# A change to a kernel

A Trainium2 kernel in Tile. Each change is traced through the code before it is run; then its result is given, and at the end why.

## The inputs

From the reference program:

~~~python
D_MODEL = 1024
BATCH = 1
SEQ = 256
DEPTH = 2
N_A_LAYERS = DEPTH // 2
N_B_LAYERS = DEPTH - N_A_LAYERS
N_DENSE_LAYERS = (DEPTH + 1) // 2
N_MOE_LAYERS = DEPTH // 2
SB_HEADS = 16
SB_HEAD_DIM = D_MODEL // SB_HEADS
DIFF_HEADS = 8
DIFF_HEAD_DIM = D_MODEL // (2 * DIFF_HEADS)
DIFF_V_DIM = 2 * DIFF_HEAD_DIM
LAMBDA_INIT_STD = 0.1
ROPE_THETA = 500000.0
ROPE_DIM = DIFF_HEAD_DIM // 4
D_FF_DENSE = 2816
N_EXPERTS = 8
TOP_K = 2
D_FF_EXPERT = 3584
BLOCK = 128
RMS_EPS = 1e-5
kernel_name = "yoco_stickbreaking_diffattn_moe_trunk"
_drawn_inputs = setup_inputs
def setup_inputs(seed: int = 0) -> dict:
    key = jax.random.key(seed)
    ks = jax.random.split(key, 24)
    f32 = jnp.float32
    D = D_MODEL
    def w(k, shape, fan_in):
        return jax.random.normal(k, shape, f32) * (fan_in ** -0.5)
    def gain(k, shape):
        return 1.0 + 0.02 * jax.random.normal(k, shape, f32)
    kv_width = 2 * DIFF_HEADS * DIFF_HEAD_DIM + DIFF_HEADS * DIFF_V_DIM
    return {
        "x": jax.random.normal(ks[0], (BATCH, SEQ, D), f32),
        "sb_norm_g": gain(ks[1], (N_A_LAYERS, D)),
        "sb_w_qkv": w(ks[2], (N_A_LAYERS, D, 3 * SB_HEADS * SB_HEAD_DIM), D),
        "sb_w_o": w(ks[3], (N_A_LAYERS, SB_HEADS * SB_HEAD_DIM, D), SB_HEADS * SB_HEAD_DIM),
        "kv_norm_g": gain(ks[4], (D,)),
        "diff_w_kv": w(ks[5], (D, kv_width), D),
        "diff_norm_g": gain(ks[6], (N_B_LAYERS, D)),
        "diff_w_q": w(ks[7], (N_B_LAYERS, D, 2 * DIFF_HEADS * DIFF_HEAD_DIM), D),
        "diff_lambda_q1": LAMBDA_INIT_STD * jax.random.normal(ks[8], (N_B_LAYERS, DIFF_HEAD_DIM), f32),
        "diff_lambda_k1": LAMBDA_INIT_STD * jax.random.normal(ks[9], (N_B_LAYERS, DIFF_HEAD_DIM), f32),
        "diff_lambda_q2": LAMBDA_INIT_STD * jax.random.normal(ks[10], (N_B_LAYERS, DIFF_HEAD_DIM), f32),
        "diff_lambda_k2": LAMBDA_INIT_STD * jax.random.normal(ks[11], (N_B_LAYERS, DIFF_HEAD_DIM), f32),
        "diff_subln_g": gain(ks[12], (N_B_LAYERS, DIFF_V_DIM)),
        "diff_w_o": w(ks[13], (N_B_LAYERS, DIFF_HEADS * DIFF_V_DIM, D), DIFF_HEADS * DIFF_V_DIM),
        "ffn_norm_g": gain(ks[14], (DEPTH, D)),
        "dense_w_gate_up": w(ks[15], (N_DENSE_LAYERS, D, 2 * D_FF_DENSE), D),
        "dense_w_down": w(ks[16], (N_DENSE_LAYERS, D_FF_DENSE, D), D_FF_DENSE),
        "moe_w_router": w(ks[17], (N_MOE_LAYERS, D, N_EXPERTS), D),
        "moe_w_gate_up": w(ks[18], (N_MOE_LAYERS, N_EXPERTS, D, 2 * D_FF_EXPERT), D),
        "moe_w_down": w(ks[19], (N_MOE_LAYERS, N_EXPERTS, D_FF_EXPERT, D), D_FF_EXPERT),
        "final_norm_g": gain(ks[20], (D,)),
    }
def setup_inputs(seed=0):
    import zlib
    import numpy as np
    out = dict(_drawn_inputs(seed))
    spreads = {}
    factors = {'diff_norm_g': 2.787,
     'diff_lambda_k1': 8.0,
     'diff_lambda_q2': 8.0,
     'final_norm_g': 8.721,
     'diff_subln_g': 3.769}
    for name, (base, spread) in spreads.items():
        noise = np.random.default_rng([zlib.crc32(name.encode()), seed]).standard_normal(out[name].shape)
        drawn = base * np.exp(spread * noise) if base else spread * noise
        out[name] = __import__('jax').numpy.asarray(drawn.astype(out[name].dtype))
    for name, factor in factors.items():
        out[name] = (out[name] * factor).astype(out[name].dtype)
    return out
~~~

## The kernel

This version passes the check below. Parts that the changes do not touch are left out, as marked.

~~~python
import math
from contextlib import ExitStack
import numpy as np
import concourse.bass as bass
import concourse.tile as tile
from concourse import mybir
from concourse._compat import with_exitstack
F32 = mybir.dt.float32
F32R = mybir.dt.float32r
I32 = mybir.dt.int32
AF = mybir.ActivationFunctionType
ALU = mybir.AluOpType
AX = mybir.AxisListType
PSUM = bass.MemoryType.PSUM
D = 1024
S = 256
FF = 2816
NE = 8
# ... lines 19 to 31 left out
def make_consts():
    c = np.zeros((128, N_CONST), np.float32)
    def put(name, a):
        lo, w = _COLS[name]
# ... lines 36 to 53 left out
class Clockwork:
    def __init__(self):
        self.now, self.n, self.due = 0, 0, []
    def later(self, steps, fn, *a):
        self.at(self.now + steps, fn, *a)
    def at(self, step, fn, *a):
        self.due.append((step, self.n, fn, a))
        self.n += 1
    def tick(self):
        self.now += 1
        ready = sorted(x[:2] + (k,) for k, x in enumerate(self.due) if x[0] <= self.now)
        for _, n, _ in ready:
            k = next(k for k, x in enumerate(self.due) if x[1] == n)
            _, _, fn, a = self.due.pop(k)
            fn(*a)
    def flush(self):
        while self.due:
            self.tick()
class Stream:
    def __init__(self, nc, raws, parts, items):
        self.nc, self.raws, self.parts, self.items = nc, raws, parts, items
        self.raw, self.split = {}, {}
# ... lines 76 to 82 left out
            t = self.raws.tile([128, ap.shape[1], ap.shape[2]], F32, name="raw")
# ... lines 84 to 86 left out
    def _split(self):
# ... lines 88 to 90 left out
        if by_column:
            b //= 2
            src = t[:, :, half * b:(half + 1) * b]
        else:
            a //= 2
            src = t[:, half * a:(half + 1) * a]
        hi = self.parts.tile([128, a, b], F32R, name="w_hi")
        lo = self.parts.tile([128, a, b], F32R, name="w_lo")
        self.nc.scalar.copy(hi, src)
        self.nc.vector.tensor_tensor(lo, src, hi.bitcast(F32), op=ALU.subtract)
# ... lines 101 to 111 left out
def trunk(ctx: ExitStack, tc: tile.TileContext, a, cst, out, dbg=None):
    nc = tc.nc
    dbg = dbg or {}
    ctx.enter_context(tc.manual_schedule())
    consts = ctx.enter_context(tc.tile_pool(name="consts", bufs=1))
    raws = ctx.enter_context(tc.tile_pool(name="raws", bufs=RAW_BUFS))
    parts = ctx.enter_context(tc.tile_pool(name="parts", bufs=SPLIT_BUFS))
    work = Clockwork()
    def up(w, col, width=512):
# ... lines 121 to 137 left out
    for part, g in ((0, 0), (1, 0), (0, 1), (1, 1), (2, 0), (2, 1)):
        items += up(wqkv, part * D + g * 512)
# ... lines 140 to 146 left out
    for g in range(2):
        items += up(wq, g * 512) + up(wkv, g * 512)
    for g in range(2):
        items += up(wkv, D + g * 512)
    items += o_loads(wo_b)
    def moe_items():
        r = []
        order = [(e, f) for e in range(NE) for f in range(0, FE, 512)]
        for k in range(len(order) + 1):
            if k < len(order):
                e, f = order[k]
                r += up(egu[e], f) + up(egu[e], FE + f)
            if k:
                e, f = order[k - 1]
                r += down(ed[e], f, 512, False)
        return r
    items += moe_items()
    h = consts.tile([128, 2, D], F32)
    C = consts.tile([128, N_CONST], F32)
# ... lines 166 to 177 stand in the diff
    def const(name):
        lo, w = _COLS[name]
        return C[:, lo:lo + w]
    ident = const("ident")
    nc.vector.memset(grow, 0.0)
    nc.vector.memset(grow0, 0.0)
# ... lines 184 to 190 stand in the diff
    W.start(1)
    nc.sync.dma_start(h[:, :, 512:], x_in[:, :, 512:])
    W.start(2)
# ... lines 194 to 199 stand in the diff
    nc.scalar.preload_act_table_set("natural_log_exp_and_others")
    nc.gpsimd.dma_start(wr, a["moe_w_router"][0].rearrange("(c p) e -> p c e", p=128))
    def late_consts():
        p = zt()
# ... lines 204 to 212 stand in the diff
        nc.vector.tensor_scalar(m[:, :n], ss, 1.0 / width, EPS, op0=ALU.mult, op1=ALU.add)
        nc.gpsimd.tensor_tensor(dst, m[:, :n], half_neg[:, :n], op=ALU.pow)
    def new_ss():
        return rms.tile([128, 2, 2], F32, name="ss")
    def squares(ss, n):
        for t in range(2):
            sq = rms.tile([128, 512], F32, name="sq", bufs=1)
            nc.scalar.activation(sq, h[:, t, n * 512:(n + 1) * 512], AF.Square, accum_out=ss[:, n, t:t + 1])
    def finish_scale(ss, r, rq=None):
        nc.vector.tensor_tensor(ss[:, 0], ss[:, 0], ss[:, 1], op=ALU.add)
        rsqrt(r, ss[:, 0], 2, D)
        if rq is not None:
            nc.vector.tensor_scalar(rq, r, 0.125, None, op0=ALU.mult)
    def new_r():
        return rms.tile([128, 2], F32, name="r"), rms.tile([128, 2], F32, name="rq")
    mm = ctx.enter_context(tc.tile_pool(name="mm", bufs=4, space=PSUM))
    zp = ctx.enter_context(tc.tile_pool(name="z", bufs=3, space=PSUM))
    op = ctx.enter_context(tc.tile_pool(name="o", bufs=1, space=PSUM))
    def zt():
        return zp.tile([128, 512], F32, name="z")
    def mt():
        return mm.tile([128, 512], F32, name="mm")
# ... lines 235 to 238 left out
    def split_t(ps, src, dsts, c0, scale):
        p = ps()
        pv = p.rearrange("p (c n) -> p c n", c=2)
        for c in range(2):
            for t in range(2):
                nc.tensor.transpose(pv[:, c, t * 128:(t + 1) * 128], src(t, c), ident)
        for hi, lo, g in dsts:
# ... lines 246 to 249 left out
            for c in range(2):
                col = gcol[:, g + scale * c:g + scale * c + 1]
# ... lines 252 to 262 left out
    def project(mm, xh, xl, width=512, nsub=4):
        ps = [mm.tile([128, 512], F32, name="mm") for _ in range(2)]
        a_n = 8 // nsub
        for s in range(nsub):
            wh, wl = W.next()
            for t in range(2):
                for k in range(a_n):
                    c = a_n * s + k
                    mm3(ps[t][:, :width], xh[:, c, t * 128:(t + 1) * 128], xl[:, c, t * 128:(t + 1) * 128],
                        wh[:, k], wl[:, k], c == 0, c == 7)
                work.tick()
        return ps
# ... lines 275 to 281 left out
    def transpose_later(dsts, half):
        for q in range(2):
            work.later(2 + q, transpose_q, zt, dsts, 2 * half + q)
    def out_project(oh, ol, ready, between):
        ps = {(n, t): mt() for n in range(2) for t in range(2)}
        def products(n, t, c, wh, wl):
            mm3(ps[n, t], oh[:, c, t * 128:(t + 1) * 128], ol[:, c, t * 128:(t + 1) * 128], wh, wl, c == 0, c == 7)
        for pair in range(4):
            while pair not in ready:
                work.tick()
            for s in range(2):
                wh, wl = W.next()
                for t in range(2):
                    for j in range(2):
                        if pair < 3:
                            products(j, t, 2 * pair + s, wh[:, 0, j * 512:(j + 1) * 512], wl[:, 0, j * 512:(j + 1) * 512])
                        else:
                            products(s, t, 6 + j, wh[:, j], wl[:, j])
                    work.tick()
                if pair == 3:
                    for t in range(2):
                        hs = h[:, t, s * 512:(s + 1) * 512]
                        nc.vector.tensor_tensor(hs, ps[s, t], hs, op=ALU.add)
                    between(s)
    xtp = ctx.enter_context(tc.tile_pool(name="xt", bufs=2))
    def new_xt():
        return (xtp.tile([128, 8, S], F32R, name="x_hi"), xtp.tile([128, 8, S], F32R, name="x_lo"))
    with ExitStack() as st:
        qk = st.enter_context(tc.tile_pool(name="qk_a", bufs=2))
        sc = st.enter_context(tc.tile_pool(name="sc_a", bufs=2))
# ... lines 312 to 319 left out
        ss = new_ss()
# ... lines 321 to 323 left out
        work.later(6, late_consts)
        oh, ol = new_xt()
        def lambdas():
            v = rms.tile([128, 512], F32, name="sq", bufs=1)
            for k, n in enumerate(["q1", "k1", "q2", "k2"]):
                nc.gpsimd.dma_start(v[:, 64 * k:64 * k + 64], a[f"diff_lambda_{n}"].to_broadcast([128, 64]))
            def finish_lambdas():
                for k in range(2):
                    nc.vector.scalar_tensor_tensor(v[:, 256:320], v[:, 128 * k:128 * k + 64], 1.0,
                                                   v[:, 128 * k + 64:128 * k + 128], op0=ALU.mult, op1=ALU.mult,
                                                   accum_out=lam[:, k:k + 1])
                nc.scalar.activation(lam[:, :2], lam[:, :2], AF.Exp)
                nc.vector.tensor_tensor(lam[:, 2:3], lam[:, 1:2], lam[:, 0:1], op=ALU.subtract)
                nc.vector.tensor_scalar(lam[:, 3:4], lam[:, 2:3], -LAMBDA_INIT, None, op0=ALU.add)
            work.later(12, finish_lambdas)
        work.later(7, lambdas)
        def to_heads(ps, scale, eng, dst):
            nat = qk.tile([128, 2, 512], F32, name="nat", bufs=1)
            for t in range(2):
                if eng == "act":
                    nc.scalar.activation(nat[:, t], ps[t], AF.Copy, scale=scale[:, t:t + 1])
                else:
                    nc.vector.tensor_scalar(nat[:, t], ps[t], scale[:, t:t + 1], None, op0=ALU.mult)
            for t in range(2):
                work.later(2 + t, to_t, nat, dst, t)
        def sb_heads(g, qT, kT, v, first, from_values):
            ws, zs, sps = {}, {}, {}
            ob = {}
            def scores(i):
                pr, r0 = i // 2, 64 * (i % 2)
                z = zs[i] = zt()
                q_, k_ = qT[r0:r0 + 64, pr], kT[r0:r0 + 64, pr]
                nc.tensor.matmul(z.rearrange("p (a b) -> p a b", b=256)[:, :, :128], k_[:, :128],
                                 q_.rearrange("p (a b) -> p a b", b=128), start=True, stop=False,
# ... lines 358 to 364 stand in the diff
                nc.scalar.activation(e, e, AF.Ln, bias=1.0)
                sp = sps[i] = sc.tile([128, 384], F32, name="sp")
                nc.vector.scalar_tensor_tensor(sp, z[:, :384], 0.0, e, op0=ALU.max, op1=ALU.add)
            def weights(i):
                z, sp = zs.pop(i), sps.pop(i)
                nc.tensor.matmul(z[:, :384], const("neg_tri"), sp, start=False, stop=False, skip_group_check=True)
                nc.tensor.matmul(z[:, 256:384], const("neg_one"), sp[:, 128:256], start=False, stop=True,
                                 skip_group_check=True)
                w = ws[i] = qk.tile([128, 384], F32, name="w", bufs=9)
                nc.scalar.activation(w, z[:, :384], AF.Exp)
            def values(i):
                w = ws.pop(i)
                if i % 4 == 0:
                    ob[i // 4] = op.tile([128, 512], F32, name="o")
                o = ob[i // 4].rearrange("p (t n) -> p t n", t=2)
                c, d = slice(i * 64, (i + 1) * 64), slice(i % 4 * 64, i % 4 * 64 + 64)
                nc.tensor.matmul(o[:, 0, d], w[:, :128], v[:, 0, c], start=i % 4 == 0, stop=True,
                                 skip_group_check=True)
                nc.tensor.matmul(o[:, 1, d], w[:, 256:384], v[:, 0, c], start=False, stop=False,
                                 skip_group_check=True)
                nc.tensor.matmul(o[:, 1, d], w[:, 128:256], v[:, 1, c], start=False, stop=True,
                                 skip_group_check=True)
            def finish(q):
                nat = qk.tile([128, 2, 256], F32, name="on")
                o = ob.pop(q).rearrange("p (t n) -> p t n", t=2)
                nc.scalar.copy(nat[:, 0], o[:, 0])
                nc.vector.tensor_copy(nat[:, 1], o[:, 1])
                def turn():
                    split_t(tp_a, lambda t, c: nat[:, t, c * 128:(c + 1) * 128], [(oh, ol, None)], 4 * g + 2 * q, 0)
                    o_ready.add(2 * g + q)
                work.later(1, turn)
# ... lines 396 to 404 left out
        o_ready = set()
# ... lines 406 to 409 left out
        for g in range(2):
            qT = qk.tile([128, 4, S], F32, name="qT")
            kT = qk.tile([128, 4, S], F32, name="kT")
# ... lines 413 to 420 left out
        ss = new_ss()
# ... lines 422 to 429 left out
    with ExitStack() as st:
        fb = st.enter_context(tc.tile_pool(name="f_sb", bufs=2))
        r, _ = new_r()
        work.later(6, finish_scale, ss, r)
        hts = {}
        def dense_down(k, after):
            ht, hl = hts.pop(k)
            n_c = f_chunks[k][1] // 128
            for n in range(2):
                ps = [mm.tile([128, 512], F32, name="mm") for _ in range(2)]
# ... lines 440 to 447 left out
                for t in range(2):
                    hs = h[:, t, n * 512:(n + 1) * 512]
                    nc.vector.tensor_tensor(hs, ps[t], hs, op=ALU.add)
                after(n)
        def turn_f(sg, ht, hl, q):
            split_t(zt, lambda t, c: sg[:, t, (2 * q + c) * 128:(2 * q + c + 1) * 128],
                    [(ht, hl, None)], 2 * q, 0)
        n_f = len(f_chunks)
        xk, xq = new_xt(), []
        ss_b = new_ss()
        def after_f(n):
            transpose_later([tuple(xq) + (24,)], n)
            work.later(4, squares, ss_b, n)
        for k in range(n_f + 1):
            if k < n_f:
                n = f_chunks[k][1]
                nsub = 4 if n == 512 else 2
                pg = project(mm, xh, xl, n, nsub)
                sg = fb.tile([128, 2, 512], F32, name="sg")
                for t in range(2):
                    nc.scalar.activation(sg[:, t, :n], pg[t][:, :n], AF.Silu, scale=r[:, t:t + 1])
                pu = project(mm, xh, xl, n, nsub)
                for t in range(2):
                    nc.vector.scalar_tensor_tensor(sg[:, t, :n], pu[t][:, :n], r[:, t:t + 1], sg[:, t, :n],
                                                   op0=ALU.mult, op1=ALU.mult)
                ht = fb.tile([128, 4, S], F32R, name="ht_hi")
                hl = fb.tile([128, 4, S], F32R, name="ht_lo")
                hts[k] = (ht, hl)
                for q in range(n // 256):
                    work.later(2 + q, turn_f, sg, ht, hl, q)
            else:
                xq.extend(new_xt())
                nc.scalar.preload_act_table(AF.Exp)
            if k:
                last = k == n_f
# ... lines 483 to 488 stand in the diff
        r, rq = new_r()
        work.later(6, finish_scale, ss_b, r, rq)
        for q in range(4):
            work.later(4 + 2 * q, transpose_q, zt, [xk + (16,)], q)
        neg_lam = lam[:, 3:4]
        oT = []
        cos4 = const("cos").rearrange("p (t o n) -> p t o n", t=2, o=1)
        sin4 = const("sin").rearrange("p (t o n) -> p t o n", t=2, o=1)
        def to_rotary(ps, scale, dst):
            nat = qk.tile([128, 2, 512], F32, name="nat", bufs=1)
            nc.scalar.activation(nat[:, 0], ps[0], AF.Copy, scale=scale[:, 0:1])
            nc.vector.tensor_scalar(nat[:, 1], ps[1], scale[:, 1:2], None, op0=ALU.mult)
            x4 = nat.rearrange("p t (n d) -> p t n d", d=64)
            rot = sc.tile([128, 2, 8, 16], F32, name="rot", bufs=1)
            nc.vector.tensor_tensor(rot[:, :, :, :8], x4[:, :, :, 8:16],
                                    sin4[:, :, :, :8].to_broadcast([128, 2, 8, 8]), op=ALU.mult)
            nc.vector.tensor_tensor(rot[:, :, :, 8:], x4[:, :, :, :8],
                                    sin4[:, :, :, 8:].to_broadcast([128, 2, 8, 8]), op=ALU.mult)
            nc.vector.tensor_tensor(x4[:, :, :, :16], x4[:, :, :, :16],
                                    cos4.to_broadcast([128, 2, 8, 16]), op=ALU.mult)
            nc.vector.tensor_tensor(x4[:, :, :, :16], x4[:, :, :, :16], rot, op=ALU.add)
            for t in range(2):
                work.later(3 + t, to_t, nat, dst, t)
        tiles = (slice(0, 128), slice(128, 384))
        def diff_heads(g, qT, kT, v, first, from_values):
            es, zs, ws, ob, wts = {}, {}, {}, {}, {}
            def scores(i, j):
                if j == 0:
                    es[i] = ([sc.tile([128, 384], F32, name=f"e{k}", bufs=4 - 2 * k) for k in range(2)],
                             sc.tile([128, 4], F32, name="m"), sc.tile([128, 4], F32, name="s"))
                e, m, s = es[i]
                z = zt()
                q_, k_ = qT[64 * j:64 * j + 64, i], kT[64 * j:64 * j + 64, i]
# ... lines 522 to 528 stand in the diff
                for t in range(2):
                    nc.vector.tensor_reduce(es[i][1][:, 2 * j + t:2 * j + t + 1], zs[i, j][:, tiles[t]], axis=AX.X,
                                            op=ALU.max, negate=True)
            def exps(i, j):
                e, m, s = es[i]
                z = zs.pop((i, j))
                for t in range(2):
                    nc.scalar.activation(e[j][:, tiles[t]], z[:, tiles[t]], AF.Exp,
                                         bias=m[:, 2 * j + t:2 * j + t + 1], accum_out=s[:, 2 * j + t:2 * j + t + 1])
            def weights(i):
                e, _, s = es.pop(i)
                c = sc.tile([128, 4], F32, name="c")
                nc.vector.reciprocal(c, s)
                nc.vector.tensor_scalar(c[:, 2:], c[:, 2:], neg_lam, None, op0=ALU.mult)
                for t in range(2):
                    e0, e1 = e[0][:, tiles[t]], e[1][:, tiles[t]]
                    nc.vector.tensor_scalar(e1, e1, c[:, 2 + t:3 + t], None, op0=ALU.mult)
                    nc.vector.scalar_tensor_tensor(e0, e0, c[:, t:t + 1], e1, op0=ALU.mult, op1=ALU.add)
                ws[i] = e[0]
            def turn(i):
                w = ws.pop(i)
                z = tp_b()
                for c in range(3):
                    nc.tensor.transpose(z[:, c * 128:(c + 1) * 128], w[:, c * 128:(c + 1) * 128], ident)
                wt = wts[i] = qk.tile([128, 384], F32, name="wt", bufs=5)
                nc.scalar.copy(wt, z[:, :384])
            def values(i):
                w = wts.pop(i)
# ... lines 557 to 559 left out
                c, d = slice(i * 128, (i + 1) * 128), slice(i % 2 * 128, i % 2 * 128 + 128)
                nc.tensor.matmul(o[:, 0, d], w[:, :128], v[:, 0, c], start=i % 2 == 0, stop=True,
                                 skip_group_check=True)
                nc.tensor.matmul(o[:, 1, d], w[:, 128:256], v[:, 0, c], start=False, stop=False,
                                 skip_group_check=True)
                nc.tensor.matmul(o[:, 1, d], w[:, 256:384], v[:, 1, c], start=False, stop=True,
                                 skip_group_check=True)
            def finish(q):
                nat = qk.tile([128, 2, 256], F32, name="on")
                ro = sc.tile([128, 2, 2], F32, name="ro")
                o = ob.pop(q).rearrange("p (t n) -> p t n", t=2)
                for t in range(2):
                    sq = rms.tile([128, 512], F32, name="sq", bufs=1)
                    ss = sc.tile([128, 2], F32, name="oss")
# ... lines 574 to 577 left out
                def scaled():
                    nc.vector.tensor_scalar(ro, ro, 1.0 - LAMBDA_INIT, None, op0=ALU.mult)
                    for t in range(2):
                        nc.vector.tensor_tensor(nat[:, t].rearrange("p (i d) -> p i d", d=128),
                                                o[:, t].rearrange("p (i d) -> p i d", d=128),
                                                ro[:, t, :, None].to_broadcast([128, 2, 128]), op=ALU.mult)
                def turn_o():
                    split_t(tp_b, lambda t, c: nat[:, t, c * 128:(c + 1) * 128], [(oT[0], oT[1], 32)], 4 * g + 2 * q, 0)
                    o_ready.add(2 * g + q)
                work.later(2, scaled)
                work.later(4, turn_o)
            last = 0
            for i in range(4):
                k = 3 * i
                for j in range(2):
                    work.at(first + k + j, scores, i, j)
                    work.at(first + k + j + 1, maxima, i, j)
                    work.at(first + k + j + 2, exps, i, j)
                work.at(first + k + 5, weights, i)
                work.at(first + k + 7, turn, i)
                last = max(first + k + 9, from_values + i // 2 * 4, last)
                work.at(last, values, i)
                if i % 2:
                    work.at(last + 1, finish, i // 2)
        o_ready = set()
        def tp_b():
            return mt() if work.now < base + 46 else zt()
        base = work.now
        vs = [qk.tile([128, 2, 512], F32, name="v") for _ in range(2)]
        for g in range(2):
            qT = qk.tile([128, 4, S], F32, name="qT")
            kT = qk.tile([128, 4, S], F32, name="kT")
            to_rotary(project(mm, *xq), rq, qT)
            if g:
                oT.extend(new_xt())
            to_rotary(project(mm, *xk), r, kT)
            diff_heads(g, qT, kT, vs[g], base + 23 + 15 * g, base + 42 + 8 * g)
        for v in vs:
# ... lines 616 to 727 stand in the diff
        def choose(e):
# ... lines 729 to 750 stand in the diff
        def slot_scales(e):
            x = xs[e]
            p = gt()
            s = x["s"].bitcast(F32)
            for t in range(2):
                nc.tensor.matmul(p[:, :2], s[:, t], rg[:, t, e], start=t == 0, stop=bool(t), skip_group_check=True)
            for t in range(2):
                nc.tensor.transpose(p[:, 128 * (t + 1):128 * (t + 2)], s[:, t], ident)
            nc.vector.tensor_copy(x["rg"], p[:, :2])
            nc.scalar.copy(x["st"], p[:, 128:384].rearrange("p (t n) -> p t n", t=2))
        def half_project(x):
            p = mm.tile([128, 512], F32, name="mm")
            for s in range(4):
                wh, wl = W.next()
                for k in range(2):
                    c = 2 * s + k
                    mm3(p, x["hi"][:, c], x["lo"][:, c], wh[:, k], wl[:, k], c == 0, c == 7)
                work.tick()
            return p
        def turn(k, hh):
# ... lines 771 to 776 stand in the diff
            nc.scalar.copy(hi, p)
            nc.vector.tensor_tensor(lo, p, hi.bitcast(F32), op=ALU.subtract)
        def expert_down(k):
            e, f = chunks[k]
            if f == 0:
                acc[e] = [op.tile([128, 512], F32, name="o"), zt()]
            hi, lo = hts.pop(k)
            for j in range(4):
                wh, wl = W.next()
                for n in range(2):
                    cols = slice(n * 512, (n + 1) * 512)
                    mm3(acc[e][n], hi[:, j], lo[:, j], wh[:, 0, cols], wl[:, 0, cols], f == 0 and j == 0,
                        f == FE - 512 and j == 3)
                work.tick()
        def give_back(e):
            x, ps = xs.pop(e), acc.pop(e)
            yh = eb.tile([128, D], F32R, name="ye_hi", bufs=1)
            yl = eb.tile([128, D], F32R, name="ye_lo", bufs=1)
            gate = x["rg"][:, 1:2]
            for n in range(2):
                cols = slice(n * 512, (n + 1) * 512)
                nc.scalar.activation(yh[:, cols], ps[n], AF.Copy, scale=gate)
                nc.vector.scalar_tensor_tensor(yl[:, cols], ps[n], gate, yh[:, cols].bitcast(F32), op0=ALU.mult,
                                               op1=ALU.subtract)
            def put(n, t):
                cols = slice(n * 512, (n + 1) * 512)
                p = gt()
                nc.tensor.matmul(p, x["st"][:, t], yh[:, cols], start=True, stop=False)
                nc.tensor.matmul(p, x["st"][:, t], yl[:, cols], start=False, stop=True)
                nc.vector.tensor_tensor(h[:, t, cols], p, h[:, t, cols], op=ALU.add)
            for n in range(2):
                for t in range(2):
                    work.later(2 + 2 * n + t, put, n, t)
        def prepare(e, at):
            work.later(at, choose, e)
# ... lines 812 to 823 stand in the diff
                    prepare(e + 1, 1)
                pg = half_project(x)
                sg = eb.tile([128, 512], F32, name="sge")
                nc.scalar.activation(sg, pg, AF.Silu, scale=x["rg"][:, 0:1])
                pu = half_project(x)
                nc.vector.scalar_tensor_tensor(sg, pu, x["rg"][:, 0:1], sg, op0=ALU.mult, op1=ALU.mult)
                work.later(3, turn, k, sg)
            else:
                work.tick()
            if k:
                expert_down(k - 1)
                if chunks[k - 1][1] == FE - 512:
# ... lines 836 to 841 stand in the diff
    with tc.If(n_most > 128):
        again = Stream(nc, raws, parts, moe_items())
        again.start()
        experts(128, again)
    r, _ = new_r()
    ss = new_ss()
    for n in range(2):
        squares(ss, n)
    finish_scale(ss, r)
    for t in range(2):
        nc.vector.scalar_tensor_tensor(h[:, t], h[:, t], r[:, t:t + 1], gf, op0=ALU.mult, op1=ALU.mult)
        nc.sync.dma_start(out[0, t * 128:(t + 1) * 128], h[:, t])
_INS = ["x", "sb_norm_g", "sb_w_qkv", "sb_w_o", "kv_norm_g", "diff_w_kv", "diff_norm_g", "diff_w_q",
        "diff_lambda_q1", "diff_lambda_k1", "diff_lambda_q2", "diff_lambda_k2", "diff_subln_g", "diff_w_o",
        "ffn_norm_g", "dense_w_gate_up", "dense_w_down", "moe_w_router", "moe_w_gate_up", "moe_w_down",
        "final_norm_g"]
def kernel(**inputs):
    import concourse.bacc as bacc
    from concourse.bass_utils import run_bass_kernel_spmd
# ... lines 861 to 863 left out
    aps = {k: nc.dram_tensor(k, v.shape, mybir.dt.from_np(v.dtype), kind="ExternalInput").ap()
           for k, v in arrays.items()}
    out = nc.dram_tensor("out", (1, S, D), F32, kind="ExternalOutput").ap()
# ... lines 867 to 870 left out
~~~

## The check

Each version is built for the chip and then run in the instruction-level simulator with its race detector on. The run must end, and the outputs must be finite and agree with the reference within bounds. A version can fail by a data race, a semaphore race, a deadlock, NaN or inf, wrong values, a read of memory that it has not written, or a refusal by the build. The simulator fills memory that was never written with NaN and refuses most reads of bytes that still belong to an earlier tile. Tile gives a tile its slot at its first write; tiles of one tag take their slots in the order in which the code first writes them, while other ready work may be reordered; a deadlock over slots is found when the kernel is built.

## Change 1, to the kernel above

~~~diff
--- before.py
+++ after.py
@@ -166,12 +166,14 @@
     grow = consts.tile([64, 128], F32)
     grow0 = consts.tile([32, 128], F32)
     ident_r = consts.tile([128, 128], F32R)
-    mask_ra = consts.tile([128, 256], F32R)
-    mask_rb = consts.tile([128, 256], F32R)
+    mask_ra = consts.tile([128, 1, 128], F32R)
+    mask_rb = consts.tile([128, 1, 128], F32R)
     gcol = consts.tile([128, 64], F32)
     half_neg = consts.tile([128, 16], F32)
     lam = consts.tile([128, 4], F32)
     wr = consts.tile([128, 8, NE], F32)
+    wr_r = consts.tile([128, 8, 2, NE], F32R)
+    tri_r = consts.tile([128, 2, 128], F32R)
     pos = consts.tile([128, 2, NE], F32)
     rg = consts.tile([128, 2, NE, 2], F32)
     most_i = consts.tile([128, 1], I32)
@@ -184,7 +186,8 @@
     nc.vector.memset(half_neg, -0.5)
     x_in = a["x"][0].rearrange("(t p) d -> p t d", p=128)
     W = Stream(nc, raws, parts, items)
-    gains = [a["sb_norm_g"][0], a["ffn_norm_g"][0], a["kv_norm_g"], a["diff_norm_g"][0]]
+    gains = [a["sb_norm_g"][0], a["ffn_norm_g"][0], a["kv_norm_g"], a["diff_norm_g"][0],
+             a["ffn_norm_g"][1]]
     nc.scalar.dma_start(grow0[0:8], gains[0].rearrange("(c p) -> c p", p=128))
     nc.sync.dma_start(h[:, :, :512], x_in[:, :, :512])
     nc.scalar.dma_start(ident, cst[:, :128])
@@ -194,6 +197,7 @@
     for k in range(1, 4):
         nc.scalar.dma_start(grow[8 * k:8 * k + 8], gains[k].rearrange("(c p) -> c p", p=128))
     nc.scalar.dma_start(grow[32:33], a["diff_subln_g"])
+    nc.scalar.dma_start(grow[40:48], gains[4].rearrange("(c p) -> c p", p=128))
     W.start(3)
     nc.sync.dma_start(C[:, 128:], cst[:, 128:])
     W.start()
@@ -204,9 +208,12 @@
         nc.tensor.transpose(p[:, :64], grow, ident[:64, :64])
         nc.vector.tensor_copy(gcol[:, 8:], p[:, 8:64])
         nc.scalar.copy(ident_r, ident)
-        for k in range(2):
-            nc.scalar.copy(mask_ra[:, k * 128:(k + 1) * 128], const("mask_a"))
-            nc.scalar.copy(mask_rb[:, k * 128:(k + 1) * 128], const("mask_b"))
+        nc.scalar.copy(mask_ra[:, 0], const("mask_a"))
+        nc.scalar.copy(mask_rb[:, 0], const("mask_b"))
+        nc.scalar.copy(tri_r[:, 0], const("before"))
+        nc.scalar.copy(tri_r[:, 1], const("one"))
+        nc.scalar.copy(wr_r[:, :, 0], wr)
+        nc.vector.tensor_tensor(wr_r[:, :, 1], wr, wr_r[:, :, 0].bitcast(F32), op=ALU.subtract)
     rms = ctx.enter_context(tc.tile_pool(name="rms", bufs=2))
     def rsqrt(dst, ss, n, width):
         m = rms.tile([128, 16], F32, name="ms")
@@ -358,7 +365,8 @@
                                  skip_group_check=True)
                 nc.tensor.matmul(z[:, 128:256], k_[:, 128:], q_[:, 128:], start=False, stop=False,
                                  skip_group_check=True)
-                nc.tensor.matmul(z[:, :256], ident_r, mask_ra, start=False, stop=False, skip_group_check=True)
+                nc.tensor.matmul(z[:, :256].rearrange("p (a b) -> p a b", a=2), ident_r,
+                                 mask_ra.to_broadcast([128, 2, 128]), start=False, stop=False, skip_group_check=True)
                 e = sc.tile([128, 384], F32, name="e")
                 nc.scalar.activation(e, z[:, :384], AF.Abs)
                 nc.scalar.activation(e, e, AF.Exp, scale=-1.0)
@@ -483,6 +491,7 @@
                 dense_down(k - 1, after_f if last else lambda n: None)
     if "h2" in dbg:
         nc.sync.dma_start(dbg["h2"].rearrange("(t p) d -> p t d", p=128), h)
+    attention = []
     with ExitStack() as st:
         qk = st.enter_context(tc.tile_pool(name="qk_b", bufs=2))
         sc = st.enter_context(tc.tile_pool(name="sc_b", bufs=2))
@@ -522,7 +531,7 @@
                 nc.tensor.matmul(z[:, :128], q_[:, :128], k_[:, :128], start=True, stop=False, skip_group_check=True)
                 nc.tensor.matmul(z[:, 128:384], q_[:, 128:], k_, start=False, stop=False, skip_group_check=True)
                 nc.tensor.matmul(z.rearrange("p (a b) -> p a b", b=256)[:, :, :128], ident_r,
-                                 mask_rb.rearrange("p (a b) -> p a b", a=2), start=False, stop=True,
+                                 mask_rb.to_broadcast([128, 2, 128]), start=False, stop=True,
                                  skip_group_check=True)
                 zs[i, j] = z
             def maxima(i, j):
@@ -616,112 +625,103 @@
             ps = project(mm, *xk)
             nc.scalar.activation(v[:, 0], ps[0], AF.Copy, scale=r[:, 0:1])
             nc.vector.tensor_scalar(v[:, 1], ps[1], r[:, 1:2], None, op0=ALU.mult)
-        gn = qk.tile([128, 2, 512], F32, name="qT")
-        nc.gpsimd.dma_start(gn.rearrange("p n d -> p (n d)"), a["ffn_norm_g"][1:2].to_broadcast([128, D]))
-        hg = []
-        ss = rms.tile([128, 2, 2], F32, name="ss")
-        hgs = {}
-        pls = []
-        def norm_half(n):
-            if not pls:
-                pls.append(op.tile([128, 512], F32, name="o"))
-            hgs[n] = qk.tile([128, 2, 512], F32, name="kT")
-            for t in range(2):
-                nc.vector.tensor_tensor(hgs[n][:, t], h[:, t, n * 512:(n + 1) * 512], gn[:, n], op=ALU.mult)
-            squares(ss, n)
-        def logits_half(n):
-            xt = qk.tile([128, 2, 4, 128], F32, name="v")
-            for t in range(2):
-                p = zt().rearrange("p (c n) -> p c n", c=4)
-                for c in range(4):
-                    nc.tensor.transpose(p[:, c], hgs[n][:, t, c * 128:(c + 1) * 128], ident)
-                if t:
-                    nc.vector.tensor_copy(xt[:, t], p)
-                else:
-                    nc.scalar.copy(xt[:, t], p)
-            for t in range(2):
-                for c in range(4):
-                    nc.tensor.matmul(pls[0][:, 8 * t:8 * t + 8], xt[:, t, c], wr[:, 4 * n + c],
-                                     start=n == 0 and t == 0 and c == 0, stop=n == 1 and c == 3,
-                                     skip_group_check=True)
-        def split_half(n):
-            if not hg:
-                hg.extend(x.rearrange("p c k -> p (c k)").rearrange("p (t d) -> p t d", t=2) for x in new_xt())
-            hg_hi, hg_lo = hg
-            for t in range(2):
-                cols = slice(n * 512, (n + 1) * 512)
-                nc.scalar.copy(hg_hi[:, t, cols], hgs[n][:, t])
-                nc.vector.tensor_tensor(hg_lo[:, t, cols], hgs[n][:, t], hg_hi[:, t, cols].bitcast(F32),
-                                        op=ALU.subtract)
-        def after_o(n):
-            if n == 0:
-                work.later(1, norm_half, 0)
-                work.later(3, logits_half, 0)
-                work.later(3, split_half, 0)
-            else:
-                norm_half(1)
-        out_project(*oT, o_ready, after_o)
-        work.flush()
-        logits_half(1)
-        r, _ = new_r()
-        finish_scale(ss, r)
-        lg = sc.tile([128, 2, NE], F32, name="lg", bufs=1)
+        attention.extend([st.pop_all()])
+    xT = new_xt()
+    ss = new_ss()
+    hg, pls = [], []
+    eb = None
+    route = {}
+    def after_b(n):
+        nonlocal eb
+        if n == 0:
+            attention.pop().close()
+            eb = ctx.enter_context(tc.tile_pool(name="expert", bufs=2))
+            route["gn"] = eb.tile([128, 2, 512], F32, name="g", bufs=1)
+            nc.gpsimd.dma_start(route["gn"].rearrange("p n d -> p (n d)"),
+                                a["ffn_norm_g"][1:2].to_broadcast([128, D]))
+        transpose_later([xT + (40,)], n)
+        work.later(4, squares, ss, n)
+    out_project(*oT, o_ready, after_b)
+    nc.scalar.preload_act_table(AF.Silu)
+    if "h3" in dbg:
+        nc.sync.dma_start(dbg["h3"].rearrange("(t p) d -> p t d", p=128), h)
+    r, _ = new_r()
+    hg_hi, hg_lo = (x.rearrange("p c k -> p (c k)").rearrange("p (t d) -> p t d", t=2) for x in new_xt())
+    def logits(n):
+        if not pls:
+            pls.append(op.tile([128, 512], F32, name="o"))
+        p = pls[0]
         for t in range(2):
-            nc.vector.tensor_scalar(lg[:, t], pls[0][:, 8 * t:8 * t + 8], r[:, t:t + 1], None, op0=ALU.mult)
+            for c in range(4 * n, 4 * n + 4):
+                cols = slice(t * 128, (t + 1) * 128)
+                nc.tensor.matmul(p[:, 16 * t:16 * t + 16], xT[0][:, c, cols],
+                                 wr_r[:, c].rearrange("p k e -> p (k e)"), start=c == 0 and t == 0,
+                                 stop=False, skip_group_check=True)
+                nc.tensor.matmul(p[:, 16 * t:16 * t + 8], xT[1][:, c, cols], wr_r[:, c, 0], start=False,
+                                 stop=c == 7, skip_group_check=True)
+    def split_half(n):
+        cols = slice(n * 512, (n + 1) * 512)
+        for t in range(2):
+            x = eb.tile([128, 512], F32, name="sge")
+            nc.vector.tensor_tensor(x, h[:, t, cols], route["gn"][:, n], op=ALU.mult)
+            nc.scalar.copy(hg_hi[:, t, cols], x)
+            nc.vector.tensor_tensor(hg_lo[:, t, cols], x, hg_hi[:, t, cols].bitcast(F32), op=ALU.subtract)
+    def small(name, shape, dtype=F32):
+        route[name] = eb.tile(shape, dtype, name=name, bufs=1)
+        return route[name]
+    def choice():
+        lg = small("lg", [128, 2, NE])
+        pv = pls[0][:, :32].rearrange("p (t k e) -> p t k e", t=2, k=2)
+        nc.vector.tensor_copy(lg, pv[:, :, 0])
+        nc.vector.tensor_tensor(lg, pv[:, :, 1], lg, op=ALU.add)
         li = lg[:, :, :, None].to_broadcast([128, 2, NE, NE])
         lj = lg[:, :, None, :].to_broadcast([128, 2, NE, NE])
-        gtr = sc.tile([128, 2, NE, NE], F32, name="gtr", bufs=1)
-        eqr = sc.tile([128, 2, NE, NE], F32, name="eqr", bufs=1)
+        gtr = small("gtr", [128, 2, NE, NE])
+        eqr = small("eqr", [128, 2, NE, NE])
         less = const("less").rearrange("p (o i j) -> p o i j", o=1, i=NE).to_broadcast([128, 2, NE, NE])
         nc.vector.tensor_tensor(eqr, lj, li, op=ALU.is_equal)
         nc.vector.tensor_tensor(eqr, eqr, less, op=ALU.mult)
         nc.vector.tensor_tensor(gtr, lj, li, op=ALU.is_gt)
         nc.vector.tensor_tensor(gtr, gtr, eqr, op=ALU.add)
-        rank = sc.tile([128, 2, NE], F32, name="rank", bufs=1)
+        rank = small("rank", [128, 2, NE])
         nc.vector.tensor_reduce(rank, gtr, axis=AX.X, op=ALU.add)
-        sel = sc.tile([128, 2, NE], F32, name="sel", bufs=1)
-        nc.vector.tensor_scalar(sel, rank, 2.0, None, op0=ALU.is_lt)
+        nc.vector.tensor_scalar(small("sel", [128, 2, NE], F32R), rank, 2.0, None, op0=ALU.is_lt)
+    def positions():
+        sel = route["sel"]
         pc = zt()
         for t in range(2):
             o = pc[:, 8 * t:8 * t + 8]
-            nc.tensor.matmul(o, const("before"), sel[:, t], start=t == 0, stop=not t, skip_group_check=True)
-        nc.tensor.matmul(pc[:, 8:16], const("one"), sel[:, 0], start=False, stop=True, skip_group_check=True)
+            nc.tensor.matmul(o, tri_r[:, 0], sel[:, t], start=t == 0, stop=not t, skip_group_check=True)
+        nc.tensor.matmul(pc[:, 8:16], tri_r[:, 1], sel[:, 0], start=False, stop=True, skip_group_check=True)
         for t in range(2):
-            nc.tensor.matmul(pc[:, 16:24], const("one"), sel[:, t], start=False, stop=bool(t), skip_group_check=True)
-        sel2 = sel.rearrange("p t e -> p (t e)")
+            nc.tensor.matmul(pc[:, 16:24], tri_r[:, 1], sel[:, t], start=False, stop=bool(t), skip_group_check=True)
         pos2 = pos.rearrange("p t e -> p (t e)")
-        nc.vector.scalar_tensor_tensor(pos2, pc[:, :16], 1.0, sel2, op0=ALU.add, op1=ALU.mult)
+        nc.vector.scalar_tensor_tensor(pos2, pc[:, :16], 1.0, sel.bitcast(F32).rearrange("p t e -> p (t e)"),
+                                       op0=ALU.add, op1=ALU.mult)
         nc.vector.tensor_scalar(pos2, pos2, -1.0, None, op0=ALU.add)
-        def gates():
-            most = sc.tile([128, 1], F32, name="most", bufs=1)
-            nc.vector.tensor_reduce(most, pc[:, 16:24], axis=AX.X, op=ALU.max)
-            nc.vector.tensor_copy(most_i, most)
-            top = sc.tile([128, 2], F32, name="top", bufs=1)
-            tot = sc.tile([128, 2], F32, name="tot", bufs=1)
-            nc.vector.tensor_reduce(top, lg, axis=AX.X, op=ALU.max, negate=True)
-            for t in range(2):
-                nc.scalar.activation(lg[:, t], lg[:, t], AF.Exp, bias=top[:, t:t + 1])
-            nc.scalar.preload_act_table(AF.Silu)
-            nc.vector.tensor_tensor(lg, lg, sel, op=ALU.mult)
-            nc.vector.tensor_reduce(tot, lg, axis=AX.X, op=ALU.add)
-            nc.vector.reciprocal(tot, tot)
-            for t in range(2):
-                nc.vector.tensor_copy(rg[:, t, :, 0], r[:, t:t + 1].to_broadcast([128, NE]))
-                nc.vector.tensor_scalar(rg[:, t, :, 1], lg[:, t], tot[:, t:t + 1], None, op0=ALU.mult)
-        split_half(1)
-        hg_hi, hg_lo = hg
-        gates()
-    if "h3" in dbg:
-        nc.sync.dma_start(dbg["h3"].rearrange("(t p) d -> p t d", p=128), h)
-    eb = ctx.enter_context(tc.tile_pool(name="expert", bufs=2))
-    x_all = [x.rearrange("p c (e n) -> p e c n", e=2) for x in new_xt()]
+        most = small("most", [128, 1])
+        nc.vector.tensor_reduce(most, pc[:, 16:24], axis=AX.X, op=ALU.max)
+        nc.vector.tensor_copy(most_i, most)
+    def gates():
+        lg, sel = route["lg"], route["sel"].bitcast(F32)
+        for t in range(2):
+            nc.vector.tensor_scalar(lg[:, t], lg[:, t], r[:, t:t + 1], None, op0=ALU.mult)
+        top, tot = small("top", [128, 2]), small("tot", [128, 2])
+        nc.vector.tensor_reduce(top, lg, axis=AX.X, op=ALU.max, negate=True)
+        for t in range(2):
+            nc.scalar.activation(lg[:, t], lg[:, t], AF.Exp, bias=top[:, t:t + 1])
+        nc.scalar.preload_act_table(AF.Silu)
+        nc.vector.tensor_tensor(lg, lg, sel, op=ALU.mult)
+        nc.vector.tensor_reduce(tot, lg, axis=AX.X, op=ALU.add)
+        nc.vector.reciprocal(tot, tot)
+        for t in range(2):
+            nc.vector.tensor_copy(rg[:, t, :, 0], r[:, t:t + 1].to_broadcast([128, NE]))
+            nc.vector.tensor_scalar(rg[:, t, :, 1], lg[:, t], tot[:, t:t + 1], None, op0=ALU.mult)
     def gt():
         return zt()
     def tt():
         return mm.tile([128, 512], F32, name="mm")
-    gf = eb.tile([128, D], F32, name="gf", bufs=1)
-    nc.gpsimd.dma_start(gf, a["final_norm_g"].rearrange("(o d) -> o d", o=1).to_broadcast([128, D]))
-    def experts(slot0, W, tick_hook=None):
+    def experts(slot0, W):
         chunks = [(e, f) for e in range(NE) for f in range(0, FE, 512)]
         per = FE // 512
         xs, acc, hts = {}, {}, {}
@@ -729,22 +729,24 @@
             x = xs[e] = {}
             x["s"] = eb.tile([128, 2, 128], F32R, name="pick")
             x["st"] = eb.tile([128, 2, 128], F32R, name="pick_t")
-            x["hi"], x["lo"] = (v[:, e % 2] for v in x_all)
+            x["hi"], x["lo"] = (eb.tile([128, 8, 128], F32R, name=f"xe_{k}") for k in ("hi", "lo"))
             x["rg"] = eb.tile([128, 2], F32, name="rge")
             slots = const("slots")[:, slot0:slot0 + 128]
             for t in range(2):
                 nc.vector.tensor_scalar(x["s"][:, t], slots, pos[:, t, e:e + 1], None, op0=ALU.is_equal)
+        def pick(p, e, hi, lo, col):
+            n = 0
+            for c in range(4):
+                cols = slice(col + c * 128, col + (c + 1) * 128)
+                for src in (hi, lo):
+                    for t in range(2):
+                        nc.tensor.matmul(p[:, c], src[:, t, cols], xs[e]["s"][:, t], start=n == 0, stop=n % 4 == 3,
+                                         skip_group_check=True)
+                        n += 1
         def gather(e, q):
             x = xs[e]
             p = gt().rearrange("p (c n) -> p c n", c=4)
-            n = 0
-            for c in range(4):
-                col = slice((4 * q + c) * 128, (4 * q + c + 1) * 128)
-                for src in (hg_hi, hg_lo):
-                    for t in range(2):
-                        nc.tensor.matmul(p[:, c], src[:, t, col], x["s"][:, t], start=n == 0, stop=n % 4 == 3,
-                                         skip_group_check=True)
-                        n += 1
+            pick(p, e, hg_hi, hg_lo, 512 * q)
             hi, lo = x["hi"][:, 4 * q:4 * q + 4], x["lo"][:, 4 * q:4 * q + 4]
             nc.scalar.copy(hi, p)
             nc.vector.tensor_tensor(lo, p, hi.bitcast(F32), op=ALU.subtract)
@@ -771,6 +773,8 @@
             p = tt().rearrange("p (c n) -> p c n", c=4)
             for c in range(4):
                 nc.tensor.transpose(p[:, c], hh[:, c * 128:(c + 1) * 128], ident)
+            split_turned(k, p)
+        def split_turned(k, p):
             hi = eb.tile([128, 4, 128], F32R, name="he_hi")
             lo = eb.tile([128, 4, 128], F32R, name="he_lo")
             hts[k] = (hi, lo)
@@ -812,12 +816,43 @@
             work.later(at + 1, gather, e, 0)
             work.later(at + 3, gather, e, 1)
             work.later(at + 5, slot_scales, e)
-        choose(0)
-        gather(0, 0)
-        gather(0, 1)
-        slot_scales(0)
+        def whole():
+            for n, at in ((0, 4), (1, 6)):
+                work.later(at, logits, n)
+                work.later(at + 1, split_half, n)
+            work.later(6, finish_scale, ss, r)
+            work.later(8, choice)
+            work.later(10, positions)
+            work.later(11, gates)
+            work.later(12, choose, 0)
+            work.later(12, gather, 0, 0)
+            work.later(14, gather, 0, 1)
+            work.later(15, slot_scales, 0)
+            pg = project(mm, *xT)
+            sg = eb.tile([128, 2, 512], F32, name="g", bufs=1)
+            for t in range(2):
+                nc.scalar.activation(sg[:, t], pg[t], AF.Silu, scale=r[:, t:t + 1])
+            pu = project(mm, *xT)
+            hi, lo = (eb.tile([128, 8, 128], F32R, name=f"xe_{k}").rearrange("p c n -> p (c n)")
+                      .rearrange("p (t f) -> p t f", t=2) for k in ("hi", "lo"))
+            for t in range(2):
+                nc.vector.scalar_tensor_tensor(sg[:, t], pu[t], r[:, t:t + 1], sg[:, t], op0=ALU.mult, op1=ALU.mult)
+                nc.scalar.copy(hi[:, t], sg[:, t])
+                nc.vector.tensor_tensor(lo[:, t], sg[:, t], hi[:, t].bitcast(F32), op=ALU.subtract)
+            work.later(4, turn_whole, hi, lo)
+        def turn_whole(hi, lo):
+            p = tt().rearrange("p (c n) -> p c n", c=4)
+            pick(p, 0, hi, lo, 0)
+            split_turned(0, p)
+        if slot0:
+            choose(0)
+            gather(0, 0)
+            gather(0, 1)
+            slot_scales(0)
         for k in range(len(chunks) + 1):
-            if k < len(chunks):
+            if k == 0 and not slot0:
+                whole()
+            elif k < len(chunks):
                 e, f = chunks[k]
                 x = xs[e]
                 if f == 512 * (per - 2) and e + 1 < NE:
@@ -836,6 +871,8 @@
                     give_back(chunks[k - 1][0])
         work.flush()
     experts(0, W)
+    gf = eb.tile([128, D], F32, name="g", bufs=1)
+    nc.gpsimd.dma_start(gf, a["final_norm_g"].rearrange("(o d) -> o d", o=1).to_broadcast([128, D]))
     if "h4" in dbg:
         nc.sync.dma_start(dbg["h4"].rearrange("(t p) d -> p t d", p=128), h)
     n_most = nc.values_load(most_i[0:1, 0:1], min_val=0, max_val=S)
~~~

### Trace

1. Hunks in order.
 - Consts: `mask_ra`, `mask_rb` become [128, 1, 128]. New `wr_r` [128, 8, 2, 8] and `tri_r` [128, 2, 128], both F32R.
 - `gains` gets a fifth entry, loaded into `grow[40:48]`.
 - `late_consts` fills the masks, `tri_r` and `wr_r`.
 - Both mask matmuls read a broadcast of step 0.
 - `attention` takes `st.pop_all()`; the pools `qk_b`, `sc_b` close in `after_b(0)`, where `eb` opens.
 - Routing becomes `logits`, `split_half`, `choice`, `positions`, `gates` on the clock, using tag "o" (one bank), "z" and `eb` tiles.
 - `x["hi"]`, `x["lo"]` become `eb` tiles `xe_hi`, `xe_lo`.
 - `whole()` computes expert 0's first chunk for all 256 tokens; `pick` then gathers.
 - `gf` moves after `experts(0, W)` under tag "g", bufs=1.

2. Constants. `grow` is zeroed, then rows 40 to 47 are loaded; `tensor_copy(gcol[:, 8:], p[:, 8:64])` puts them in columns 40 to 47, and `transpose_later([xT + (40,)], n)` names that base. Rows 8 to 31 and row 32 do not overlap it. `wr` is written by its DMA before `late_consts` is issued; `wr_r[:, :, 0]` is written by the scalar copy before the subtract reads it. The SBUF growth of consts is 512 + 1024 - 1024 = 512 bytes, small.

3. Masks. The moving operand `mask_ra.to_broadcast([128, 2, 128])` has 256 columns with partitions still in dim 0, which is what the Trainium skill's SBUF page asks for. The outputs are [128, 2, 128], so the element counts agree: the old two copies held equal data. This closes.

4. Does closing the attention pools early free a tile still to be used? `out_project` runs `while pair not in ready: work.tick()` for pairs 0 to 3 before the products of pair 3, so all four `turn_o` have issued, and with them the last reads of `nat`, `ro`, `w`, `v`. `between(0)` comes after. No pool is opened between `sc_b` and `eb`, so the stack order holds. `eb = None` in `trunk` makes the `nonlocal` legal. The first writer in the reused bytes is the DMA into `gn`, which Tile orders after the released tiles' accesses.

5. Clock. Let T be the time of `between(0)`. Half 0 transposes are due T+2, T+3 and its squares T+4. The s=1 pass ticks to T+2, so chunk pair 0 of `xT` is written before `out_project` returns. `between(1)` sits at T+2: transposes at T+4, T+5, squares at T+6. `whole` is entered at T+2: `logits(0)` T+6, `split_half(0)` T+7, `logits(1)` and `finish_scale` T+8, `split_half(1)` T+9, `choice` T+10, `positions` T+12, `gates` T+13, `choose` and the first gather T+14, second gather T+16, `slot_scales` T+17.

6. Does `project(mm, *xT)` read chunks before they are written? s=0 reads c 0, 1 (written at T+2). Its ticks reach T+4. s=1 reads c 2, 3 (written T+3). s=2 starts at T+6 and reads 4, 5 (written T+4). s=3 reads 6, 7 (written T+5). `pg` ends at T+10, and its Silu reads `r`, written at T+8. Closed.

7. Slots of `x_hi`, `x_lo`, two each. At T+2 `oT` holds one; `xq` and `xk` have had their last projections, so `xT` gets the other. `hg` is first written at T+7, after the last matmul on `oT` was issued. `xT` and `hg` then stand together; nothing else takes the tag.

8. Tag "g", one slot: `gn` is last read in `split_half(1)` at T+9; `sg` is first written after `pg`, at T+10. `gf` is written after all of expert work. No writer needs a later reader. "sge" has two slots, and `split_half` writes four short-lived tiles of it.

9. PSUM. `pls` takes "o" after the attention's last `o` was read by `scaled`; it is released by `choice`, before `acc[0]` needs it at about T+26. "z" holds transposes, `pc` and gathers, each evacuated in the function that fills it. "mm": `pg` two, `pu` two, then `half_project` and `tt()` in freed slots. 4 + 3 + 1 banks as before.

10. Accumulation in `logits`. Only c=0, t=0 has `start`. The PSUM page of the Trainium skill says `first_mm` clears the whole bank's bits, and a write where the bit is clear overwrites. That matmul comes first, so t=1's columns 16 to 31 are overwritten at c=0. Columns 0 to 7 of each token tile collect hi·hi and lo·hi, columns 8 to 15 hi·lo. The lo matmul follows the hi one, so it adds. Columns 8 to 15 never get a `stop`, which has no effect on the data.
 `choice` copies one half, then adds the other: one PSUM input per instruction, legal for VectorE.

11. Values. The logits are unscaled by `r`, but `r` is positive per token, so ranks are unchanged; `gates` multiplies `lg` by `r` before the maximum. `sel` is 0 or 1 in F32R, and the triangle and ones are exact. The dropped product lo·lo is of second order, so a flipped top-2 is unlikely, though not computable on paper.

12. `whole` to `turn_whole`. `pu` ends at T+18. `hi`, `lo` are [128, 2, 512] views, so `src[:, t, cols]` is 128 tokens by 128 features and `pick` gives features by slots, as the old transpose did. It is due T+22, the fourth tick of k=1's first `half_project`, so `hts[0]` exists before `expert_down(0)` at T+26. `xs[0]` has been filled since T+17. Weights: `moe_items` gives up, up for k=0, and `project` takes 4 + 4 halves of items, two chunks each, as `half_project` does.

13. Slots of `xe_*`, two each: expert 0 (from T+14), the `whole` pair (from T+18), expert 1 (k=5 or later). Must expert 1 wait for expert 0's slot? The `whole` pair is released after T+22, and slots come from a free pool, so expert 1 takes that one. Expert 2 takes expert 0's. Closed.

14. Space. `eb` holds roughly g 4, sge 4, pick and pick_t 4, xe 16, he 8, ye 8 KiB and under 2 of small tiles: about 46 KiB. The closed `qk_b` alone, with nat 4, qT 8, kT 8, v 8, wt 7.5 and on 4, is 39.5, and `sc_b` adds over 10. So `eb` takes no more than the closed pools did.

15. Second pass: `experts(128, again)` skips `whole`, does `choose(0)` and gathers from `hg`, which stays live; "g" is not written inside the `If`, so `gf` survives to the end. `gates` uses Exp between Silu calls; that costs table loads only.

16. Weighing: no access was found without an earlier writer, and no slot waits on a later release. The riskiest new access is `sg` taking the single "g" slot from `gn`, closed by `work.later(at + 1, split_half, n)` falling at T+9, before `pg` ends at T+10. Remaining doubt lies in router precision and in builder rules for small F32R operands. The forecast is a pass.

Verdict before the run: it passes the check (chance of passing: 80 in 100).

### Result

The version passed the check.

## Why change 1 passed

A near version deadlocked:

~~~text
DeadlockException: Deadlock detected!
Tile raw_3955 (needed by I-3956, InstDMACopy from kernel.py::84) is waiting for a slot of tag 'raw' (without tag= or offset=, a tile's tag is its name) of pool 'raws' (bufs=9); all of that tag's slots are held by raw_3226, raw_3295, raw_3389, raw_3512, raw_3607, raw_3666, raw_3728, raw_3789, raw_3875.
Tile g_3946 (needed by I-3947, InstActivation from kernel.py::834) is waiting for a slot of tag 'g' (without tag= or offset=, a tile's tag is its name) of pool 'expert' (bufs=1); all of that tag's slots are held by g_3749.
If the tiles on a line above must be live at the same time, raise bufs= for their tag or give some of them another tag.
[cut]
~~~

From that version to this one:

~~~diff
--- before.py
+++ after.py
@@ -820,5 +820,5 @@
             for n, at in ((0, 4), (1, 6)):
                 work.later(at, logits, n)
-                work.later(at + 3, split_half, n)
+                work.later(at + 1, split_half, n)
             work.later(6, finish_scale, ss, r)
             work.later(8, choice)
~~~

The place most likely to break is the single slot of tag "g" in pool `expert`. `route["gn"]` holds it until its last reader, the multiply in `split_half(1)`. `whole` then writes `sg`, also `name="g", bufs=1`, with the Silu activations that follow `project(mm, *xT)`.

That `project` makes 4 × 2 = 8 ticks. In this version `work.later(at + 1, split_half, n)` puts the two halves at ticks 5 and 7 after entry to `whole`. All four reads of `gn`, two in each half, are therefore issued before the Silu.

With `at + 3` they fall at ticks 7 and 9. The Silu is issued after tick 8, so it waits for the slot of `gn`, whose last reader stands behind it in the code. The message agrees: `g_3946`, needed by an InstActivation, waits while `g_3749` holds the only slot. `g_3749` is likely `gn`, since the message does not give its source name. The wait on tag 'raw' is likely a consequence, because the weight stream stalls behind the blocked work.

The build finds this, so no program reaches a chip.

The trace in hindsight. The forecast was right. Step 16 decided it: `split_half(1)` at T+9, `pg` ending at T+10. Recounted from entry at T+2, these are ticks 7 and 8, so the margin is one tick; `at + 3` gives T+11, past it. Step 8 rests on the same count.

Step 8 is wrong in one harmless point: `gf` is written after `experts(0, W)` but before the second pass inside the `If`, which, as step 15 says, does not write tag "g". Step 9 leaves out that `acc[e]` also holds a `zt()` tile from T+26, though its statement about transposes, `pc` and gathers stands. Steps 2, 5 and 6 rest on the left-out body of `transpose_q` for the gain column and the chunk order, without saying so. The result settles, for this check, the router precision and the F32R operand rules that step 16 left open.

To carry over. Where `tc.manual_schedule()` keeps every engine in code order and deferred work reads a tile whose tag has one slot, count the ticks to its last read and to the next tile's first write of that tag; the read must be issued first, or at least must not wait for work behind that write.
